# A change to a kernel

A Trainium2 kernel in Tile. Each change is traced through the code before it is run; then its result is given, and at the end why.

## The inputs

From the reference program:

~~~python
D_MODEL = 1024
BATCH = 1
SEQ = 256
DEPTH = 2
DEC_BATCH = 1
DEC_SEQ = 32
PAST_LEN = 512
CHUNK = 64
N_META = 16
H_RET = 4
DK_RET = D_MODEL // 8
DV_RET = 2 * DK_RET
H_SB = 8
D_SB = D_MODEL // 8
Q_BLOCK = 128
POOL_WINDOWS = (2, 4, 8, 16)
N_POOL_GROUPS = 4
D_POOL = D_MODEL
DG_POOL = D_POOL // N_POOL_GROUPS
POOL_BUF = max(POOL_WINDOWS) - 1
N_BRANCH = 3
D_BRANCH = D_MODEL
D_FF = ((8 * D_MODEL // 3 + 127) // 128) * 128
ROPE_BASE = 10000.0
LN_EPS = 1e-5
ALPHA = (2 * DEPTH) ** 0.25
BETA = (8 * DEPTH) ** -0.25
IN_SPLITS = (H_RET * DK_RET, H_RET * DK_RET, H_RET * DV_RET, H_RET * DV_RET,
             H_SB * D_SB, H_SB * D_SB, H_SB * D_SB, D_POOL, N_BRANCH * D_MODEL)
D_IN = sum(IN_SPLITS)
kernel_name = 'hybrid_retention_stickbreak_pool_stream'
_drawn_inputs = setup_inputs
def setup_inputs(seed: int = 0) -> dict:
    key = jax.random.key(seed)
    ks = jax.random.split(key, 20)
    f32 = jnp.float32
    nrm = lambda k, shape: jax.random.normal(k, shape, f32)
    return {
        'x_prompt': nrm(ks[0], (BATCH, SEQ, D_MODEL)),
        'x_sample': nrm(ks[1], (DEC_BATCH, DEC_SEQ, D_MODEL)),
        'cache_sb_k': nrm(ks[2], (DEPTH, DEC_BATCH, PAST_LEN, H_SB, D_SB)),
        'cache_sb_v': nrm(ks[3], (DEPTH, DEC_BATCH, PAST_LEN, H_SB, D_SB)),
        'state_ret': 0.5 * nrm(ks[4], (DEPTH, DEC_BATCH, H_RET, DK_RET, DV_RET)),
        'state_pool': nrm(ks[5], (DEPTH, DEC_BATCH, POOL_BUF, D_POOL)),
        'meta_tokens': nrm(ks[6], (N_META, D_MODEL)),
        'w_in': nrm(ks[7], (DEPTH, D_MODEL, D_IN)) * D_MODEL ** -0.5,
        'ret_norm_g': 1.0 + 0.1 * nrm(ks[8], (DEPTH, H_RET, DV_RET)),
        'pool_mix_w': nrm(ks[9], (DEPTH, N_POOL_GROUPS, DG_POOL, DG_POOL)) * DG_POOL ** -0.5,
        'pool_scale': 1.0 + 0.1 * nrm(ks[10], (DEPTH, D_POOL)),
        'w_branch': nrm(ks[11], (DEPTH, N_BRANCH, D_BRANCH, D_MODEL)) * (D_BRANCH ** -0.5 * BETA),
        'w_out': nrm(ks[12], (DEPTH, D_MODEL, D_MODEL)) * (D_MODEL ** -0.5 * BETA),
        'ffn1_up': nrm(ks[13], (DEPTH, D_MODEL, 2 * D_FF)) * D_MODEL ** -0.5,
        'ffn1_down': nrm(ks[14], (DEPTH, D_FF, D_MODEL)) * (D_FF ** -0.5 * BETA),
        'ffn2_up': nrm(ks[15], (DEPTH, D_MODEL, 2 * D_FF)) * D_MODEL ** -0.5,
        'ffn2_down': nrm(ks[16], (DEPTH, D_FF, D_MODEL)) * (D_FF ** -0.5 * BETA),
        'ln_g': 1.0 + 0.1 * nrm(ks[17], (DEPTH, 3, D_MODEL)),
        'ln_b': 0.02 * nrm(ks[18], (DEPTH, 3, D_MODEL)),
    }
def setup_inputs(seed=0):
    import zlib
    import numpy as np
    out = dict(_drawn_inputs(seed))
    spreads = {}
    factors = {'cache_sb_k': 7.931,
     'cache_sb_v': 3.026,
     'state_pool': 3.698,
     'ret_norm_g': 6.93,
     'pool_scale': 4.793}
    for name, (base, spread) in spreads.items():
        noise = np.random.default_rng([zlib.crc32(name.encode()), seed]).standard_normal(out[name].shape)
        drawn = base * np.exp(spread * noise) if base else spread * noise
        out[name] = jnp.asarray(drawn.astype(out[name].dtype))
    for name, factor in factors.items():
        out[name] = (out[name] * factor).astype(out[name].dtype)
    return out
~~~

## The kernel

This version passes the check below. Parts that the changes do not touch are left out, as marked.

~~~python
import math
from contextlib import ExitStack
import numpy as np
import concourse.bass as bass
import concourse.tile as tile
from concourse import mybir
from concourse._compat import with_exitstack
F32 = mybir.dt.float32
F32R = mybir.dt.float32r
AF = mybir.ActivationFunctionType
ALU = mybir.AluOpType
D = 1024
KD = 8
SEQ = 256
DEPTH = 2
SMP = 32
PAST = 512
META = 16
MP = META + SEQ
T = MP + SMP
HR = 4
DV = 256
HS = 8
POOLB = 15
DFF = 2816
KF = DFF // 128
EPS = 1e-5
ALPHA = (2 * DEPTH) ** 0.25
EPS_S = EPS / (ALPHA * ALPHA)
SCALE = 128.0 ** -0.5
TW = T + 2
UCHUNKS = 16
TPD = 8
NRAW = 5
AHEAD = 3
TPB = 8
NT_T = 16
LN_SET, SIG_SET = "natural_log_exp_and_others", "sigmoid_and_others"
NT_W = 7
def weight_tiles(l):
    out = []
    def chunk(name, pre, ks, n):
        for k in ks:
            out.append((name, pre, k, n))
    for j in range(KF):
        chunk("ffn1_up", (l,), range(KD), j)
        chunk("ffn1_up", (l,), range(KD), KF + j)
    for n in range(KD):
        chunk("ffn1_down", (l,), range(KF), n)
    for g in range(2):
        for base in (32, 40, 24):
            for i in range(4):
                chunk("w_in", (l,), range(KD), base + 4 * g + i)
    for n in range(24):
        chunk("w_in", (l,), range(KD), n)
    for n in range(KD):
        chunk("w_in", (l,), range(KD), 64 + n)
        chunk("w_branch", (l, 1), range(KD), n)
    for n in POOL_ORDER:
        chunk("w_in", (l,), range(KD), 48 + n)
    for n in range(KD):
        chunk("w_in", (l,), range(KD), 56 + n)
        chunk("w_branch", (l, 0), range(KD), n)
    for g in POOL_GROUPS:
        for n in range(2):
            chunk("pool_mix_w", (l, g), range(2), n)
    for n in range(KD):
        chunk("w_in", (l,), range(KD), 72 + n)
        chunk("w_branch", (l, 2), range(KD), n)
    for n in range(KD):
        chunk("w_out", (l,), range(KD), n)
    for j in range(KF):
        chunk("ffn2_up", (l,), range(KD), j)
        chunk("ffn2_up", (l,), range(KD), KF + j)
    for n in range(KD):
        chunk("ffn2_down", (l,), range(KF), n)
    return out
POOL_GROUPS = (3, 2, 1, 0)
POOL_ORDER = tuple(2 * g + i for g in POOL_GROUPS for i in range(2))
def tables():
    t = {}
    t["ident"] = np.eye(128, dtype=np.float32)
    t["ones"] = np.full((128, 128), 1.0 / 1024, np.float32)
    i = np.arange(128)
    low = (i[None, :] < i[:, None]).astype(np.float32)
    t["low"] = low
    d1 = np.zeros((128, 416), np.float32)
    d1[:, 16:144] = 1 - low
    d1[:, 288:416] = 1 - low
    t["d1p"] = d1
    r = np.arange(128) % 32
    c = np.arange(32)
    vn = (c[None, :] < r[:, None]).astype(np.float32)
    cm = np.arange(16)
    vm = ((cm[None, :] < r[:, None]) & (r[:, None] < 16)).astype(np.float32)
    vis = np.concatenate([vn, vm], 1)
    t["vis"] = vis
    d1s = np.zeros((128, 560), np.float32)
    d1s[:, 512:] = 1 - vis
    t["d1s"] = d1s
    half = 64
    inv = np.float32(10000.0) ** (-np.arange(half, dtype=np.float32) / np.float32(half))
    pos = np.concatenate([np.arange(MP), META + PAST + np.arange(SMP)]).astype(np.float32)
    ang = (inv[:, None].astype(np.float32) * pos[None, :]).astype(np.float32)
    cos = np.cos(ang).astype(np.float32)
    sin = np.sin(ang).astype(np.float32)
    cos2 = np.concatenate([cos, cos], 0)
# ... lines 108 to 119 left out
        same = (np.arange(48)[None, :] < 16) == (np.arange(48)[:, None] < 16)
# ... lines 121 to 132 left out
    t["eps"] = np.stack([np.full(128, EPS_S), np.full(128, EPS)], 1).astype(np.float32)
    return t, [float(np.exp(lg[h] * 32.0)) for h in range(HR)]
TABLES, GAMMA32 = tables()
TAB_OFF = {}
# ... lines 137 to 140 left out
TAB_W = _o
VEC_RG, VEC_PS = 96, 112
VEC_W = 128
@with_exitstack
def trunk(ctx, tc, xT, wts, kc_d, vc_d, s0_d, sp_d, vec_d, tab_d, y_d, kv_d, ret_d, pool_d):
    nc = tc.nc
    PSUM = bass.MemoryType.PSUM
    const = ctx.enter_context(tc.tile_pool(name="const", bufs=1))
    quad = ctx.enter_context(tc.tile_pool(name="quad", bufs=21))
    wraw = ctx.enter_context(tc.tile_pool(name="wraw", bufs=NRAW))
    whl = ctx.enter_context(tc.tile_pool(name="whl", bufs=4))
    tmp = ctx.enter_context(tc.tile_pool(name="tmp", bufs=2))
    psd = ctx.enter_context(tc.tile_pool(name="psd", bufs=3, space=PSUM))
    psa = ctx.enter_context(tc.tile_pool(name="psa", bufs=5, space=PSUM))
    V, A, G, PE, SP = nc.vector, nc.scalar, nc.gpsimd, nc.tensor, nc.sync
    def newquad(name, dt=F32):
        return quad.tile([128, 4, TW], dt, tag="q", name=name)
    def pair(name):
        return [newquad(f"{name}{i}") for i in range(2)]
    def pair_r(name):
        return ([newquad(f"{name}h{i}", F32R) for i in range(2)],
                [newquad(f"{name}l{i}", F32R) for i in range(2)])
    def t304(name, dt=F32):
        return tmp.tile([128, T], dt, tag="t", name=name, bufs=NT_T)
    def t560(name, dt=F32):
        return tmp.tile([128, 560], dt, tag="w", name=name, bufs=NT_W)
    def pa():
        return psa.tile([128, 512], F32, tag="a", name="pa")
    def tt(e, out, a, b, op):
        e.tensor_tensor(out=out, in0=a, in1=b, op=op)
    def stt(e, out, a, s, b, op0, op1):
        e.scalar_tensor_tensor(out=out, in0=a, scalar=s, in1=b, op0=op0, op1=op1)
    def act(out, in_, f=AF.Copy, **kw):
        A.activation(out, in_, f, **kw)
    tab = const.tile([128, TAB_W], F32, name="tab")
    vec = const.tile([128, VEC_W], F32, name="vec")
    onesr = const.tile([128, 2, 128], F32R, name="onesr")
    def TB(k):
        o, s = TAB_OFF[k]
        ap = tab[:, o:o + int(np.prod(s))]
        if len(s) == 2:
            ap = ap.rearrange("p (a b) -> p a b", a=s[0])
        return ap
    ident = TB("ident")
    ntiles = wts.shape[0] * TPD
    raws, his, los = {}, {}, {}
    state = {"raw": 0, "blk": 0, "pos": 0}
    def fetch(i):
        if i < wts.shape[0]:
            raws[i] = wraw.tile([128, TPD * 128], F32, tag="raw", name="raw")
            SP.dma_start(out=raws[i], in_=wts[i])
    def prep_hi(b):
        if b * TPB < ntiles:
            hi = whl.tile([128, TPB * 128], F32R, tag="hi", name="whi", bufs=AHEAD + 2)
            act(hi, raws[b])
            his[b] = hi
    def prep_lo(b):
        if b * TPB < ntiles:
            lo = whl.tile([128, TPB * 128], F32R, tag="lo", name="wlo", bufs=AHEAD + 1)
            tt(V, lo, raws[b], his[b].bitcast(F32), ALU.subtract)
            los[b] = lo
            raws.pop(b)
            fetch(b + NRAW)
    def begin(h, hl):
        A.preload_act_table_set(SIG_SET)
        raws[0] = wraw.tile([128, TPD * 128], F32, tag="raw", name="raw")
        parts = ((0, 2), (2, 4), (4, 8))
        for a, b in parts:
            q = slice(a % 4, a % 4 + b - a)
            SP.dma_start(out=raws[0][:, a * 128:b * 128], in_=wts[0, :, a * 128:b * 128])
            SP.dma_start(out=h[a // 4][:, q, 0:T], in_=xT[a // 4, :, q])
        for i in range(1, NRAW):
            fetch(i)
        hi = whl.tile([128, TPB * 128], F32R, tag="hi", name="whi", bufs=AHEAD + 2)
        lo = whl.tile([128, TPB * 128], F32R, tag="lo", name="wlo", bufs=AHEAD + 1)
        for a, b in parts:
            p = slice(a * 128, b * 128)
            act(hi[:, p], raws[0][:, p])
            tt(V, lo[:, p], raws[0][:, p], hi[:, p].bitcast(F32), ALU.subtract)
            for n in range(a, b):
                split(hl[0][n // 4][:, n % 4, 0:T], hl[1][n // 4][:, n % 4, 0:T], h[n // 4][:, n % 4, 0:T])
        his[0], los[0] = hi, lo
        raws.pop(0)
        fetch(NRAW)
        prep_hi(1)
        state["blk"] = 1
    def wtile():
        p = state["pos"]
        state["pos"] += 1
        b = p // TPB
        while state["blk"] <= b + AHEAD:
            prep_hi(state["blk"] + 1)
            prep_lo(state["blk"])
            state["blk"] += 1
        his.pop(b - 1, None)
        los.pop(b - 1, None)
        hi, lo = his[b], los[b]
        o = (p % TPB) * 128
        return hi[:, o:o + 128], lo[:, o:o + 128]
    side = []
    def pump(n=2):
        for g in list(side[:n]):
            try:
                next(g)
            except StopIteration:
                side.remove(g)
    def drain():
        while side:
            pump(2)
    later = []
    def defer(n, fn):
        later.append([n, fn])
    def flush_later():
        for e in list(later):
            later.remove(e)
            e[1]()
    def tick():
        for e in list(later):
            e[0] -= 1
            if e[0] <= 0:
                later.remove(e)
                e[1]()
    stages = []
    def start(gen):
        try:
            next(gen)
            stages.append(gen)
        except StopIteration:
            pass
    def advance():
        for g in list(stages):
            try:
                next(g)
            except StopIteration:
                stages.remove(g)
    def settle():
        while stages:
            advance()
    def dense(xs, c0, c1=T, pool=None, nside=2):
        pump(nside)
        tick()
        ps = pa() if pool == "a" else psd.tile([128, 512], F32, tag="d", name="pd")
        n = len(xs)
        o = ps[:, c0:c1]
        for k, (xh, xl) in enumerate(xs):
            wh, wl = wtile()
            PE.matmul(o, wh, xh[:, c0:c1], start=(k == 0), stop=False)
            PE.matmul(o, wh, xl[:, c0:c1], start=False, stop=False)
            PE.matmul(o, wl, xh[:, c0:c1], start=False, stop=(k == n - 1))
        advance()
        return ps
    def hl_list(hl, n):
        return [(hl[0][k // 4][:, k % 4], hl[1][k // 4][:, k % 4]) for k in range(n)]
    def split(hi, lo, src, e=None):
        act(hi, src)
        tt(e or V, lo, src, hi.bitcast(F32), ALU.subtract)
    def rstd0(y, var, eps_i):
        act(y, var, AF.Ln, bias=TB("eps")[:, eps_i:eps_i + 1])
        act(y, y, AF.Exp, scale=-0.5)
    def rstd1(y, t, var, eps_i):
        tt(V, t, y, y, ALU.mult)
        stt(V, t, var, (EPS_S, EPS)[eps_i], t, ALU.add, ALU.mult)
        V.tensor_scalar(out=t, in0=t, scalar1=-0.5, scalar2=1.5, op0=ALU.mult, op1=ALU.add)
        tt(V, y, y, t, ALU.mult)
    def copy_to(dst, x, b):
        if b is None:
            act(dst, x)
        else:
            act(dst, x, AF.Identity, bias=b)
    def sigmoid_to(dst, x, b):
        if b is None:
            act(dst, x, AF.Sigmoid)
        else:
            act(dst, x, AF.Sigmoid, bias=b)
    def mul_to(dst, x, b, y):
        if b is None:
            tt(V, dst, y, x, ALU.mult)
        else:
            stt(V, dst, x, b, y, ALU.add, ALU.mult)
    def split_t(x):
        n = x.shape[-1]
        hi, lo = t304("st_hi", F32R)[:, 0:n], t304("st_lo", F32R)[:, 0:n]
        split(hi, lo, x)
        return hi, lo
    def mean(i, parts, c):
        p = pa()
        PE.matmul(p[:, c], onesr[:, i], parts[0], start=True, stop=False)
        PE.matmul(p[:, c], onesr[:, i], parts[1], start=False, stop=True)
        return p
    class Norm:
        def __init__(self, h, c0, gi, final=False):
            self.h, self.c0, self.gi, self.final = h, c0, gi, final
            self.c = slice(c0, T)
            self.gb = vec[:, gi * 16:gi * 16 + 16].rearrange("p (n t) -> p n t", t=2)
            self.s, self.q, self.ready = t304("lns"), t304("lnq"), False
            A.preload_act_table_set(LN_SET)
            self.pending, self.used = [], 0
            if not final:
                self.un = pair_r("un")
                for i in range(2):
                    gb = self.gb[:, 4 * i:4 * i + 4]
                    hi, lo = self.un[0][i][:, :, T:TW], self.un[1][i][:, :, T:TW]
                    act(hi, gb)
                    tt(V, lo, gb, hi.bitcast(F32), ALU.subtract)
        def r(self, n):
            return self.h[n // 4][:, n % 4, self.c]
        def chunk(self, n, ps, scale):
            c, r = self.c, self.r(n)
            stt(V, r, ps[:, c], scale, r, ALU.mult, ALU.add)
            if n == 1:
                self.s0 = t304("ln0", F32R)
                tt(G, self.s0[:, c], self.r(0), r, ALU.add)
            elif n == 2:
                p = pa()
                PE.matmul(p[:, c], onesr[:, 0], self.s0[:, c], start=True, stop=True)
                self.piv = t304("lnp")
                act(self.piv[:, c], p[:, c])
            elif n == 3:
                for i in range(4, KD):
                    tt(G, self.r(i), self.r(i), self.piv[:, c], ALU.subtract)
            for i in {3: (0, 1), 4: (2, 3, 4)}.get(n, (n,) if n > 4 else ()):
                start(self.centre(i))
        def centre(self, n):
            c, r = self.c, self.r(n)
            e = V if n >= 6 else G
            if n < 4:
                tt(V, r, r, self.piv[:, c], ALU.subtract)
            if not self.final:
                hi, lo, g = self.un[0][n // 4][:, n % 4, c], self.un[1][n // 4][:, n % 4, c], self.gb[:, n, 0:1]
                act(hi, r, AF.Copy, scale=g)
            sq = t304("sq") if n else self.q
            act(sq[:, c], r, AF.Square)
            if self.final and n == KD - 1:
                self.sq = sq
                return
            if n == 1:
                tt(e, self.s[:, c], self.r(0), r, ALU.add)
# ... lines 378 to 380 left out
            if not self.final:
                stt(V, lo, r, g, hi.bitcast(F32), ALU.mult, ALU.subtract)
            if n:
                tt(e, self.q[:, c], self.q[:, c], sq[:, c], ALU.add)
        def stats(self, p1, p2):
            c = self.c
            self.nm, self.var, self.rs, self.rt = t304("lnn"), t304("lnv"), t304("rs_y"), t304("rs_t")
            nm, v = self.nm[:, c], self.var[:, c]
            act(v, p1[:, c], AF.Square)
            V.tensor_scalar(out=nm, in0=p1[:, c], scalar1=-1.0, scalar2=None, op0=ALU.mult)
            tt(V, v, p2[:, c], v, ALU.subtract)
            rstd0(self.rs[:, c], v, 0)
            if not self.final:
                A.preload_act_table_set(SIG_SET)
        def newton(self):
            c = self.c
            rstd1(self.rs[:, c], self.rt[:, c], self.var[:, c], 0)
        def run(self):
            c = self.c
            parts = [split_t(x[:, c]) for x in (self.s, self.q)]
            yield
            self.stats(*[mean(1, p, c) for p in parts])
            yield
            self.newton()
            self.ready = True
            self.hl = pair_r("hn")
            yield
            yield
            for n in range(KD + 2):
                if n < KD:
                    self.scale(n)
                if 1 <= n <= KD:
                    r, gb = self.r(n - 1), self.gb[:, n - 1]
                    act(r, r, AF.Identity, scale=gb[:, 0:1], bias=gb[:, 1:2])
                    act(self.hl[0][(n - 1) // 4][:, (n - 1) % 4, self.c], r)
                if n >= 2:
                    i, j = (n - 2) // 4, (n - 2) % 4
                    hi, lo = self.hl[0][i][:, j, self.c], self.hl[1][i][:, j, self.c]
                    tt(V, lo, self.r(n - 2), hi.bitcast(F32), ALU.subtract)
                yield
        def scale(self, n):
            r = self.r(n)
            tt(G, r, r, self.nm[:, self.c], ALU.add)
            tt(G, r, r, self.rs[:, self.c], ALU.mult)
        def finish(self):
            c = self.c
            p1, p2 = pa(), pa()
            one = TB("ones")
            PE.matmul(p1[:, c], one, self.s[:, c], start=True, stop=False)
            PE.matmul(p2[:, c], one, self.q[:, c], start=True, stop=False)
            PE.matmul(p1[:, c], one, self.r(KD - 1), start=False, stop=True)
            PE.matmul(p2[:, c], one, self.sq[:, c], start=False, stop=True)
            self.stats(p1, p2)
            for n in range(KD):
                tt(G if n in (2, 5) else V, self.r(n), self.r(n), self.nm[:, c], ALU.add)
            self.newton()
            for n in range(KD):
                r, gb = self.r(n), self.gb[:, n]
                tt(G if n in (3, 5) else V, r, r, self.rs[:, c], ALU.mult)
                if n in (1, 6, 7):
                    V.tensor_scalar(out=r, in0=r, scalar1=gb[:, 0:1], scalar2=gb[:, 1:2], op0=ALU.mult, op1=ALU.add)
                else:
                    act(r, r, AF.Identity, scale=gb[:, 0:1], bias=gb[:, 1:2])
                if n % 2:
                    m = n % 4 - 1
                    SP.dma_start(out=y_d[n // 4, :, m:m + 2], in_=self.h[n // 4][:, m:m + 2, META:T])
        def value(self, ps, c0):
            c = slice(c0, T)
            cc = tmp.tile([128, 2], F32, tag="cc", name="cc", bufs=7)
            V.tensor_copy(cc, ps[:, T:TW])
            t = t304("un")
            stt(V, t[:, c], self.nm[:, c], cc[:, 0:1], ps[:, c], ALU.mult, ALU.add)
            tt(G, t[:, c], t[:, c], self.rs[:, c], ALU.mult)
            return t, cc[:, 1:2]
        def dense(self, c0, epi):
            i = self.used
            self.used += 1
            if i >= UCHUNKS:
                ps = dense(hl_list(self.hl, KD), c0)
                start(epi(ps, None))
                return
            ps = dense(hl_list(self.un, KD), c0, TW, pool="a" if i in (3, 4, 5) else None)
            if i == 0:
                self.gen = self.run()
                side.insert(0, self.gen)
            self.pending.append((ps, c0, epi))
            if i == UCHUNKS - 1:
                while self.gen in side:
                    pump(1)
            k = 0
            while self.ready and self.pending and (k < 2 or i == UCHUNKS - 1):
                p, o, e = self.pending.pop(0)
                start(e(*self.value(p, o)))
                k += 1
    class Plain:
        def __init__(self, hl):
            self.hl = hl
        def dense(self, c0, epi):
            start(epi(dense(hl_list(self.hl, KD), c0), None))
    def ffn(h, src, gi, c0, final):
        c = slice(c0, T)
        nq = (KF + 3) // 4
        sh = [newquad(f"sh{i}", F32R) for i in range(nq)]
        sl = [newquad(f"sl{i}", F32R) for i in range(nq)]
        def gate(box):
            def epi(x, b):
                sg = t304("sg")
                if b is not None:
                    yield
                sigmoid_to(sg[:, c], x[:, c], b)
                if b is not None:
                    yield
                mul_to(sg[:, c], x[:, c], b, sg[:, c])
                box.append(sg)
            return epi
        def up(box, j):
            def epi(x, b):
                if b is not None:
                    yield
                    yield
                sg = box.pop()
                mul_to(sg[:, c], x[:, c], b, sg[:, c])
                hi, lo = sh[j // 4][:, j % 4, c], sl[j // 4][:, j % 4, c]
                act(hi, sg[:, c])
                yield
                tt(G if b is None else V, lo, sg[:, c], hi.bitcast(F32), ALU.subtract)
            return epi
        for j in range(KF):
            box = []
            src.dense(c0, gate(box))
            src.dense(c0, up(box, j))
        settle()
        ss = [(sh[k // 4][:, k % 4], sl[k // 4][:, k % 4]) for k in range(KF)]
        nrm = Norm(h, c0, gi, final)
        for n in range(KD):
            pr = dense(ss, c0)
            nrm.chunk(n, pr, 0.5 / ALPHA)
        settle()
        return nrm
    def sb_load(l, g):
        kc = [newquad("kc") for _ in range(2)]
        vc = [newquad("vc") for _ in range(2)]
        for i in range(2):
            SP.dma_start(out=kc[i].rearrange("p a b -> p (a b)")[:, 0:1024], in_=kc_d[l, 2 * g + i])
            SP.dma_start(out=vc[i].rearrange("p a b -> p (a b)")[:, 0:1024], in_=vc_d[l, 2 * g + i])
        return kc, vc
    def flat(q):
        return q.rearrange("p a b -> p (a b)")
    def vt_of(vt, i):
        return flat(vt[i // 2])[:, (i % 2) * 512:(i % 2) * 512 + 512]
    def v_transposes(vs, i, vt):
        p = pa()
        src = vs[:, i]
        PE.transpose(p[:, 0:128], src[:, 16:144], ident)
        PE.transpose(p[:, 128:256], src[:, 144:272], ident)
        PE.transpose(p[0:32, 256:384], src[:, 0:32], ident)
        PE.transpose(p[0:32, 384:512], src[:, 272:304], ident)
        o = vt_of(vt, i)
        act(o[:, 0:256], p[:, 0:256])
        V.tensor_copy(o[0:32, 256:512], p[0:32, 256:512])
    def sb_sample(c0, ks, qs, kc, vc, vt, oh, ol):
        meta = c0 == 0
        W = 560 if meta else 544
        pz, pn = pa(), pa()
        for i in range(4):
            PE.matmul(pz[32 * i:32 * i + 32, :], qs[:, i, 272:304],
                      flat(kc[i // 2])[:, (i % 2) * 512:(i % 2) * 512 + 512], start=True, stop=True)
        for i in range(4):
            PE.matmul(pn[32 * i:32 * i + 32, 0:32], qs[:, i, 272:304], ks[:, i, 272:304], start=True, stop=True)
            if meta:
                PE.matmul(pn[32 * i:32 * i + 32, 32:48], qs[:, i, 0:32], ks[:, i, 0:16], start=True, stop=True)
        X = t560("X")
        Y = t560("Y")
# ... lines 554 to 559 left out
        V.tensor_tensor_scan(out=rev(X), data0=rev(X), data1=rev(TB("d1s")), initial=1.0,
                             op0=ALU.mult, op1=ALU.max)
        tt(V, Y[:, 0:W - 1], Y[:, 0:W - 1], X[:, 1:W], ALU.mult)
        yield
        p = pa()
        p2 = pa()
        for k in range(4):
            PE.transpose(p[:, k * 128:k * 128 + 128], Y[:, k * 128:k * 128 + 128], ident)
# ... lines 568 to 576 left out
        yield
        po = pa()
        for k in range(5):
            for i in range(4):
                r = slice(32 * i, 32 * i + 32)
                if k < 4:
                    w = wt[:, k * 128 + 32 * i:k * 128 + 32 * i + 32]
                    v = flat(vc[i // 2])[:, (i % 2) * 512 + k * 128:(i % 2) * 512 + k * 128 + 128]
                else:
                    w, v = wn[0:32, r], vt_of(vt, i)[0:32, 384:512]
                PE.matmul(po[r, 0:128], w, v, start=(k == 0), stop=(k == 4))
# ... lines 588 to 596 left out
        yield
        p = pa()
        for k in range(n):
            PE.transpose(p[:, k * 128:k * 128 + 128], ot[:, k * 128:k * 128 + 128], ident)
# ... lines 601 to 604 left out
    def sb_prompt(ks, qs, vt, i, oh, ol):
        pz = pa()
        PE.matmul(pz[:, 0:144], qs[:, i, 16:144], ks[:, i, 0:144], start=True, stop=True)
        PE.matmul(pz[:, 144:416], qs[:, i, 144:272], ks[:, i, 0:272], start=True, stop=True)
        X = t560("X")
        Y = t560("Y")
        W = 416
# ... lines 612 to 616 left out
        V.tensor_tensor_scan(out=rev(X), data0=rev(X), data1=rev(TB("d1p")), initial=1.0,
                             op0=ALU.mult, op1=ALU.max)
        tt(V, Y[:, 0:W - 1], Y[:, 0:W - 1], X[:, 1:W], ALU.mult)
        yield
        p, p2 = pa(), pa()
        PE.transpose(p[:, 0:128], Y[:, 16:144], ident)
        PE.transpose(p[:, 128:256], Y[:, 160:288], ident)
# ... lines 624 to 630 left out
        yield
        po = pa()
        v = vt_of(vt, i)
        PE.matmul(po[:, 0:256], v[:, 0:128], wt[:, 0:256], start=True, stop=False)
        PE.matmul(po[:, 128:256], v[:, 128:256], wt[:, 256:384], start=False, stop=False)
        PE.matmul(po[:, 0:256], v[0:16, 256:384], wm[0:16, 0:256], start=False, stop=True)
        split(oh[:, i, 16:272], ol[:, i, 16:272], po[:, 0:256])
    def rotary(dst, c0, scale=None):
        def epi(ps, b):
            c = slice(c0, T)
            cos, sin = TB("rot")[:, 0, c], TB("rot")[:, 1, c]
            t = t304("rt")
            for o, a, r in ((dst[:, c], ps[:, c], cos), (t[0:64, c], ps[64:128, c], sin[64:128]),
                            (t[64:128, c], ps[0:64, c], sin[0:64])):
                if scale is None:
                    tt(V, o, a, r, ALU.mult)
                else:
                    stt(V, o, a, scale, r, ALU.mult, ALU.mult)
            tt(G, dst[:, c], dst[:, c], t[:, c], ALU.add)
            yield
        return epi
    def vr_transposes(vr, j, vt):
        p = pa()
        src = vr[j // 4][:, j % 4]
        PE.transpose(p[:, 0:128], src[:, 0:128], ident)
        PE.transpose(p[:, 128:256], src[:, 128:256], ident)
        PE.transpose(p[0:48, 256:384], src[:, 256:304], ident)
        h, e = j // 2, j % 2
        hi, lo = [flat(vt[k][h // 2])[:, (h % 2) * 512:(h % 2) * 512 + 512]
                  .rearrange("p (a b) -> p a b", a=2)[:, :, e * 128:e * 128 + 128] for k in range(2)]
        split(hi, lo, p[:, 0:256].rearrange("p (a b) -> p a b", a=2))
        V.tensor_copy(flat(vt[2])[0:48, j * 128:j * 128 + 128], p[0:48, 256:384])
    def ret_head(l, c0, h, qr, kr, vt, s0, od, var):
        vh, vl = [flat(vt[k][h // 2])[:, (h % 2) * 512:(h % 2) * 512 + 512] for k in range(2)]
        vc = flat(vt[2])[0:48, h * 256:h * 256 + 256]
        p, pk = pa(), pa()
        q, k = qr[:, h], kr[:, h]
        PE.matmul(p[:, c0:272], k[:, 0:128], q[:, c0:272], start=True, stop=True)
# ... lines 669 to 683 left out
        qd = tmp.tile([128, SMP], F32, tag="qd", name="qd")
# ... lines 685 to 687 left out
        xbh, xbl = t304("xbh", F32R)[:, 0:272], t304("xbl", F32R)[:, 0:272]
        a = slice(c0, 400)
        act(xah[:, a], xa[:, a])
        act(xbh, xb)
        tt(V, xal[:, a], xa[:, a], xah[:, a].bitcast(F32), ALU.subtract)
        tt(V, xbl, xb, xbh.bitcast(F32), ALU.subtract)
        yield
        o = od[h // 2]
        st = t560("st")
        for e in range(2):
            po = pa()
            s = slice(128 * e, 128 * e + 128)
            s2 = slice(256 + 128 * e, 384 + 128 * e)
            for i, (w, x) in enumerate(((vh, xah), (vh, xal), (vl, xah))):
                PE.matmul(po[:, a], w[:, s], x[:, a], start=(i == 0), stop=False)
            PE.matmul(po[:, 400:432], flat(s0)[:, h * 256 + 128 * e:h * 256 + 128 * e + 128], qd,
                      start=False, stop=False)
            for w, x in ((vh, xbh), (vh, xbl), (vl, xbh)):
                PE.matmul(po[:, 128:400], w[:, s2], x, start=False, stop=False)
            PE.matmul(po[:, 256:432], vc[:, s], xc[0:48, 0:176], start=False, stop=True)
            act(o[:, 2 * (h % 2) + e, c0:272], po[:, c0:272])
            act(o[:, 2 * (h % 2) + e, 272:304], po[:, 400:432])
            V.tensor_copy(st[:, s], po[:, 272:400])
        pst = pa()
        PE.matmul(pst[:, 0:256], xc[0:48, 176:304], vc, start=True, stop=True)
        stt(V, st[:, 256:512], flat(s0)[:, h * 256:h * 256 + 256], GAMMA32[h], pst[:, 0:256], ALU.mult, ALU.add)
        G.dma_start(out=ret_d[l, h], in_=st[:, 0:512])
        c = slice(c0, T)
        o0, o1 = o[:, 2 * (h % 2), c], o[:, 2 * (h % 2) + 1, c]
        sm = t304("rsm")
# ... lines 718 to 720 left out
        pm = mean(0, sm, c)
        tt(V, o0, o0, pm[:, c], ALU.subtract)
        tt(V, o1, o1, pm[:, c], ALU.subtract)
        s0q, s1q = t304("sq"), t304("sq")
        act(s0q[:, c], o0, AF.Square)
# ... lines 726 to 732 left out
    def ret_finish(c0, od, var, gs, oh, ol):
        c = slice(c0, T)
        y = newquad("rsy")
        t = newquad("rst")
# ... lines 737 to 740 left out
        for k in range(2):
            b = slice(2 * k, 2 * k + 2)
            rstd1(y[:, b, c], t[:, b, c], var[:, b, c], 1)
            yield
            last = None
            for j in [*range(4 * k, 4 * k + 4), None]:
# ... lines 747 to 752 left out
                if last:
                    tt(V, last[0], last[1], last[2].bitcast(F32), ALU.subtract)
                last = (lo, o, hi)
                yield
    def inter(a, b):
        gens = [a, b]
        while gens:
            for g in list(gens):
                try:
                    next(g)
                except StopIteration:
                    gens.remove(g)
            yield
    def ret_all(l, c0, qr, kr, vtr, s0, od, var, gs, rh, rl):
        for k in range(2):
            yield from inter(*[ret_head(l, c0, 2 * k + i, qr, kr, vtr, s0, od, var) for i in range(2)])
        for i in range(2):
            rh.append(newquad("rh", F32R))
            rl.append(newquad("rl", F32R))
        yield from ret_finish(c0, od, var, gs, rh, rl)
    def pool_chunk(l, n, ps, sp, pl, ph, plo, np_, c0):
# ... lines 774 to 785 left out
        lo = 0
# ... lines 787 to 791 left out
        if c0 == 0:
            tt(G, src[:, 16:32], src[:, 16:32], TB("corr")[:, g], ALU.mult)
        pd = t304("pd")
        def rest():
            stt(V, pd[:, c0:272], src[:, 16 + c0:288], 1.0 / w, u[:, 16 + c0:288], ALU.mult, ALU.subtract)
            stt(V, pd[:, 272:304], src[:, 304:336], 1.0 / w, u[:, 304:336], ALU.mult, ALU.subtract)
            c = slice(c0, T)
            split(ph[n // 4][:, n % 4, c], plo[n // 4][:, n % 4, c], pd[:, c])
        defer(3, rest)
    def branch(b, hl, br, c0, mix, mhl):
        c = slice(c0, T)
        bs = hl_list(br, KD)
        def fin(n, gt, pp):
            m = mix[n // 4][:, n % 4, c]
            if b == 1:
                tt(V, m, gt[:, c], pp[:, c], ALU.mult)
                return
            tt(V, gt[:, c], gt[:, c], pp[:, c], ALU.mult)
            late = mhl is not None and n == KD - 1
            if not late:
                yield
            tt(V if late else G, m, m, gt[:, c], ALU.add)
            if mhl is not None:
                if not late:
# ... lines 816 to 818 left out
                if not late:
                    yield
                tt(V, lo, m, hi.bitcast(F32), ALU.subtract)
        for n in range(KD):
            pg = dense(hl, c0)
            gt = t304("gt")
            act(gt[:, c], pg[:, c], AF.Sigmoid)
            start(fin(n, gt, dense(bs, c0)))
    with tc.manual_schedule():
        h, hl = pair("x"), pair_r("x")
        begin(h, hl)
        defer(6, lambda: SP.dma_start(out=vec, in_=vec_d))
        defer(9, lambda: SP.dma_start(out=tab, in_=tab_d))
        G.memset(onesr[:, 0].bitcast(F32), 1.0 / 256)
        G.memset(onesr[:, 1].bitcast(F32), 1.0 / 1024)
        src = Plain(hl)
        for l in range(DEPTH):
            last = l == DEPTH - 1
            c0 = META if last else 0
            c = slice(c0, T)
            nrm = ffn(h, src, l * 3, 0, False)
            oh, ol = [], []
            for g in range(2):
                kc, vc = sb_load(l, g)
                ks, vs, qs = newquad("ks"), newquad("vs"), newquad("qs")
                vt = [newquad("vt") for _ in range(2)]
                def k_epi(i, ks=ks, g=g):
                    def epi(x, b):
                        if b is not None:
                            yield
                        copy_to(ks[:, i, 0:T], x[:, 0:T], b)
                        if i == 3:
                            defer(3, lambda: SP.dma_start(out=kv_d[l, 0, g], in_=ks[:, :, 0:T]))
                    return epi
                def v_epi(i, vs=vs, vt=vt, g=g):
                    def epi(x, b):
                        if b is not None:
                            yield
                        copy_to(vs[:, i, 0:T], x[:, 0:T], b)
                        defer(2, lambda: v_transposes(vs, i, vt))
                        if i == 3:
                            defer(3, lambda: SP.dma_start(out=kv_d[l, 1, g], in_=vs[:, :, 0:T]))
                    return epi
                def q_epi(i, qs=qs):
                    def epi(x, b):
                        if b is not None:
                            yield
                        copy_to(qs[:, i, c], x[:, c], b)
                    return epi
                for i in range(4):
                    nrm.dense(0, k_epi(i))
                for i in range(4):
                    nrm.dense(0, v_epi(i))
                for i in range(4):
                    nrm.dense(c0, q_epi(i))
                oh.append(newquad("oh", F32R))
                ol.append(newquad("ol", F32R))
                def sb_tasks(g=g, ks=ks, qs=qs, kc=kc, vc=vc, vt=vt):
                    settle()
                    side.append(sb_sample(c0, ks, qs, kc, vc, vt, oh[g], ol[g]))
                    for i in range(4):
                        side.append(sb_prompt(ks, qs, vt, i, oh[g], ol[g]))
                defer(4 - 3 * g, sb_tasks)
            xs = hl_list(nrm.hl, KD)
            qr, kr = newquad("qr"), newquad("kr")
            for i in range(HR):
# ... lines 885 to 890 left out
            s0 = newquad("s0")
            SP.dma_start(out=flat(s0)[:, 0:1024], in_=s0_d[l])
            for j in range(KD):
                p = dense(xs, 0)
                act(vr[j // 4][:, j % 4, 0:T], p[:, 0:T])
                defer(2, lambda j=j: vr_transposes(vr, j, vtr))
            gs = pair("gs")
            for j in range(KD):
                p = dense(xs, c0)
                sg = t304("sg")
                act(sg[:, c], p[:, c], AF.Sigmoid)
# ... lines 902 to 906 left out
            rh, rl = [], []
            side.append(ret_all(l, c0, qr, kr, vtr, s0, od, var, gs, rh, rl))
            mix = pair("mix")
            branch(1, xs, (oh, ol), c0, mix, None)
            settle()
            sp = tmp.tile([128, 8, 16], F32, tag="spool", name="spool", bufs=1)
            SP.dma_start(out=sp, in_=sp_d[l])
            np_ = tmp.tile([128, 2, 8, POOLB], F32, tag="npool", name="npool", bufs=1)
            ph, plo = pair_r("pl")
            for n in POOL_ORDER:
                p = dense(xs, 0)
                pool_chunk(l, n, p, sp, None, ph, plo, np_, c0)
            defer(4, lambda np_=np_: SP.dma_start(out=pool_d[l], in_=np_))
            drain()
            branch(0, xs, (rh, rl), c0, mix, None)
            oph, opl = pair_r("op")
            for g in POOL_GROUPS:
# ... lines 924 to 944 left out
def kernel(**inputs):
# ... lines 946 to 949 left out
    xT = x.T.reshape(2, 4, 128, T).transpose(0, 2, 1, 3)
    tiles = [t for l in range(DEPTH) for t in weight_tiles(l)]
    wts = np.empty((len(tiles) // TPD, 128, TPD, 128), np.float32)
    for i, (name, pre, k, n) in enumerate(tiles):
        wts[i // TPD, :, i % TPD] = a[name][pre][k * 128:k * 128 + 128, n * 128:n * 128 + 128]
    wts = wts.reshape(len(tiles) // TPD, 128, TPD * 128)
# ... lines 956 to 970 left out
    args = [nc.dram_tensor(k, v.shape, mybir.dt.from_np(v.dtype), kind="ExternalInput").ap()
            for k, v in arrays.items()]
    args += [nc.dram_tensor(k, s, F32, kind="ExternalOutput").ap() for k, s in outs.items()]
# ... lines 974 to 985 left out
~~~

## The check

Each version is built for the chip and then run in the instruction-level simulator with its race detector on. The run must end, and the outputs must be finite and agree with the reference within bounds. A version can fail by a data race, a semaphore race, a deadlock, NaN or inf, wrong values, a read of memory that it has not written, or a refusal by the build. The simulator fills memory that was never written with NaN and refuses most reads of bytes that still belong to an earlier tile. Tile gives a tile its slot at its first write; tiles of one tag take their slots in the order in which the code first writes them, while other ready work may be reordered; a deadlock over slots is found when the kernel is built.

## Change 1, to the kernel above

~~~diff
--- before.py
+++ after.py
@@ -37,20 +37,25 @@
 NT_T = 16
 LN_SET, SIG_SET = "natural_log_exp_and_others", "sigmoid_and_others"
 NT_W = 7
+LEAD, LEAD_K = 3, (range(0, 6), range(6, KD))
+FIRST, FIRST_K = 2, (range(0, 2), range(2, 4), range(4, KD))
 def weight_tiles(l):
     out = []
     def chunk(name, pre, ks, n):
         for k in ks:
             out.append((name, pre, k, n))
-    for j in range(KF):
-        chunk("ffn1_up", (l,), range(KD), j)
-        chunk("ffn1_up", (l,), range(KD), KF + j)
+    def product(name, ns, first=False):
+        n, parts = (FIRST, FIRST_K) if first else (LEAD, LEAD_K)
+        for ks in parts:
+            for i in ns[:n]:
+                chunk(name, (l,), ks, i)
+        for i in ns[n:]:
+            chunk(name, (l,), range(KD), i)
+    ups = [i for j in range(KF) for i in (j, KF + j)]
+    product("ffn1_up", ups, l == 0)
     for n in range(KD):
         chunk("ffn1_down", (l,), range(KF), n)
-    for g in range(2):
-        for base in (32, 40, 24):
-            for i in range(4):
-                chunk("w_in", (l,), range(KD), base + 4 * g + i)
+    product("w_in", [base + 4 * g + i for g in range(2) for base in (32, 40, 24) for i in range(4)])
     for n in range(24):
         chunk("w_in", (l,), range(KD), n)
     for n in range(KD):
@@ -69,9 +74,7 @@
         chunk("w_branch", (l, 2), range(KD), n)
     for n in range(KD):
         chunk("w_out", (l,), range(KD), n)
-    for j in range(KF):
-        chunk("ffn2_up", (l,), range(KD), j)
-        chunk("ffn2_up", (l,), range(KD), KF + j)
+    product("ffn2_up", ups)
     for n in range(KD):
         chunk("ffn2_down", (l,), range(KF), n)
     return out
@@ -203,27 +206,30 @@
             fetch(b + NRAW)
     def begin(h, hl):
         A.preload_act_table_set(SIG_SET)
-        raws[0] = wraw.tile([128, TPD * 128], F32, tag="raw", name="raw")
-        parts = ((0, 2), (2, 4), (4, 8))
-        for a, b in parts:
-            q = slice(a % 4, a % 4 + b - a)
-            SP.dma_start(out=raws[0][:, a * 128:b * 128], in_=wts[0, :, a * 128:b * 128])
-            SP.dma_start(out=h[a // 4][:, q, 0:T], in_=xT[a // 4, :, q])
-        for i in range(1, NRAW):
+        for i in range(2):
+            raws[i] = wraw.tile([128, TPD * 128], F32, tag="raw", name="raw")
+        parts = ((0, 0, 2, (0, 2)), (0, 2, 4, None), (0, 4, 8, (2, 4)), (1, 0, 4, (4, 6)), (1, 4, 8, (6, 8)))
+        for i, a, b, x in parts:
+            SP.dma_start(out=raws[i][:, a * 128:b * 128], in_=wts[i, :, a * 128:b * 128])
+            if x:
+                q = slice(x[0] % 4, x[0] % 4 + 2)
+                SP.dma_start(out=h[x[0] // 4][:, q, 0:T], in_=xT[x[0] // 4, :, q])
+        for i in range(2, NRAW):
             fetch(i)
-        hi = whl.tile([128, TPB * 128], F32R, tag="hi", name="whi", bufs=AHEAD + 2)
-        lo = whl.tile([128, TPB * 128], F32R, tag="lo", name="wlo", bufs=AHEAD + 1)
-        for a, b in parts:
+        for i in range(2):
+            his[i] = whl.tile([128, TPB * 128], F32R, tag="hi", name="whi", bufs=AHEAD + 2)
+            los[i] = whl.tile([128, TPB * 128], F32R, tag="lo", name="wlo", bufs=AHEAD + 1)
+        for i, a, b, x in parts:
             p = slice(a * 128, b * 128)
-            act(hi[:, p], raws[0][:, p])
-            tt(V, lo[:, p], raws[0][:, p], hi[:, p].bitcast(F32), ALU.subtract)
-            for n in range(a, b):
+            act(his[i][:, p], raws[i][:, p])
+            tt(V, los[i][:, p], raws[i][:, p], his[i][:, p].bitcast(F32), ALU.subtract)
+            for n in range(*(x or (0, 0))):
                 split(hl[0][n // 4][:, n % 4, 0:T], hl[1][n // 4][:, n % 4, 0:T], h[n // 4][:, n % 4, 0:T])
-        his[0], los[0] = hi, lo
-        raws.pop(0)
-        fetch(NRAW)
-        prep_hi(1)
-        state["blk"] = 1
+        for i in range(2):
+            raws.pop(i)
+            fetch(NRAW + i)
+        prep_hi(2)
+        state["blk"] = 2
     def wtile():
         p = state["pos"]
         state["pos"] += 1
@@ -289,6 +295,25 @@
             PE.matmul(o, wl, xh[:, c0:c1], start=False, stop=(k == n - 1))
         advance()
         return ps
+    def dense_lead(specs, parts, between=None):
+        out = []
+        for p, ks in enumerate(parts):
+            for i, (xs, c0, c1, pool) in enumerate(specs):
+                if p == 0:
+                    pump(2)
+                    tick()
+                    out.append(pa() if pool == "a" else psd.tile([128, 512], F32, tag="d", name="pd"))
+                o = out[i][:, c0:c1]
+                for k in ks:
+                    (xh, xl), (wh, wl) = xs[k], wtile()
+                    PE.matmul(o, wh, xh[:, c0:c1], start=(k == 0), stop=False)
+                    PE.matmul(o, wh, xl[:, c0:c1], start=False, stop=False)
+                    PE.matmul(o, wl, xh[:, c0:c1], start=False, stop=(k == len(xs) - 1))
+                if p == len(parts) - 1:
+                    advance()
+            if p == 0 and between:
+                between()
+        return out
     def hl_list(hl, n):
         return [(hl[0][k // 4][:, k % 4], hl[1][k // 4][:, k % 4]) for k in range(n)]
     def split(hi, lo, src, e=None):
@@ -334,7 +359,7 @@
             self.gb = vec[:, gi * 16:gi * 16 + 16].rearrange("p (n t) -> p n t", t=2)
             self.s, self.q, self.ready = t304("lns"), t304("lnq"), False
             A.preload_act_table_set(LN_SET)
-            self.pending, self.used = [], 0
+            self.pending, self.lead, self.used = [], [], 0
             if not final:
                 self.un = pair_r("un")
                 for i in range(2):
@@ -452,6 +477,9 @@
             stt(V, t[:, c], self.nm[:, c], cc[:, 0:1], ps[:, c], ALU.mult, ALU.add)
             tt(G, t[:, c], t[:, c], self.rs[:, c], ALU.mult)
             return t, cc[:, 1:2]
+        def begin(self):
+            self.gen = self.run()
+            next(self.gen)
         def dense(self, c0, epi):
             i = self.used
             self.used += 1
@@ -459,10 +487,15 @@
                 ps = dense(hl_list(self.hl, KD), c0)
                 start(epi(ps, None))
                 return
+            if i < LEAD:
+                self.lead.append((c0, epi))
+                if i == LEAD - 1:
+                    specs = [(hl_list(self.un, KD), o, TW, None) for o, _ in self.lead]
+                    self.pending += [(p, o, e) for p, (o, e) in zip(dense_lead(specs, LEAD_K, self.begin), self.lead)]
+                    next(self.gen)
+                    side.insert(0, self.gen)
+                return
             ps = dense(hl_list(self.un, KD), c0, TW, pool="a" if i in (3, 4, 5) else None)
-            if i == 0:
-                self.gen = self.run()
-                side.insert(0, self.gen)
             self.pending.append((ps, c0, epi))
             if i == UCHUNKS - 1:
                 while self.gen in side:
@@ -474,8 +507,15 @@
                 k += 1
     class Plain:
         def __init__(self, hl):
-            self.hl = hl
+            self.hl, self.lead = hl, []
         def dense(self, c0, epi):
+            if len(self.lead) < FIRST:
+                self.lead.append(epi)
+                if len(self.lead) == FIRST:
+                    specs = [(hl_list(self.hl, KD), c0, T, None)] * FIRST
+                    for p, e in zip(dense_lead(specs, FIRST_K), self.lead):
+                        start(e(p, None))
+                return
             start(epi(dense(hl_list(self.hl, KD), c0), None))
     def ffn(h, src, gi, c0, final):
         c = slice(c0, T)
~~~

### Trace

1. The diff in order.
- Constants: `LEAD, LEAD_K` = 3, (0..5, 6..7). `FIRST, FIRST_K` = 2, (0..1, 2..3, 4..7).
- `weight_tiles`: `product` reorders the DRAM weight stream for `ffn1_up`, the 24 stick-breaking `w_in` chunks and `ffn2_up`.
- `begin`: weight blocks 0 and 1 are both prepared in pieces (tags `raw`, `hi`, `lo`), and `blk` starts at 2.
- `dense_lead`: several accumulation groups are interleaved by k range, on tag `d`.
- `Norm`: a `lead` list and a method `begin`. The first three products are gathered, and the generator is stepped by hand.
- `Plain`: the first two products are gathered.

2. Does the host order match the consumption order in layer 0? `product(..., first=True)` emits n0 k0,1 (tiles 0,1), n22 k0,1 (2,3), n0 k2,3 (4,5), n22 k2,3 (6,7), n0 k4..7 (8..11), n22 k4..7 (12..15). `dense_lead` loops over parts, then specs, then ks, calling `wtile()` each time, which is the same sequence. From tile 16 the stream is n1, n23, ... with full k, as `dense` consumes it. `ups` is (j, KF+j), matching the gate and up calls. They agree.

3. The norm-fed streams. `ffn1_up` in layer 1, `w_in` in both layers and `ffn2_up` in both are built with `LEAD_K`: 3x6 tiles, then 3x2, which is 24 in all. In the w_in list, g=0 and base 32 come first, so the lead holds 32, 33, 34. The kernel's first calls are `nrm.dense(0, k_epi(i))` for i = 0, 1, 2, and i = 3 then takes chunk 35. For the ffn, the lead is gate 0, up 0, gate 1. Tile totals are unchanged, so the division by TPD is too. The source switch after layer 0 and the second norm lie in lines left out; the printed `src` argument and the `l == 0` flag are consistent with them.

4. Weight rings at start-up. `raw` has 5 slots. Blocks 0 and 1 are first written by the part DMAs, then 2, 3, 4 by `fetch`. All readers of blocks 0 and 1 are written before `raws.pop(i)` and `fetch(NRAW + i)`, so block 5 takes block 0's slot and block 6 takes block 1's, each behind finished readers. Could the SP queue block itself? `fetch(5)` waits on ACT and V work that needs only DMAs issued earlier on SP, so no cycle forms.

5. `hi` has 5 slots and `lo` has 4. `begin` writes hi 0, 1, 2 and lo 0, 1. The first `wtile` has b=0 and runs while `blk <= 3`: hi 3, lo 2, fetch 7; then hi 4, lo 3, fetch 8; `blk` = 4. Live are hi 0..4 (5) and lo 0..3 (4), exactly the slots. At b=1 hi 5 and lo 4 take the slots of block 0, whose matmuls all precede. A middle trip has the same shape: the lead crosses block edges, but each tile is used directly after its `wtile()`, so a popped block is never needed again. Nothing overruns.

6. Coverage in `begin`. Raw 0 columns come as 0:2, 2:4, 4:8 and raw 1 as 0:4, 4:8. The x pieces (0,2), (2,4), (4,6), (6,8) give slices 0:2 and 2:4 of h[0], then of h[1]. Each `act`/`tt` pair covers the same column ranges, and `range(*(0, 0))` is empty for the part without x. All eight x chunks are split before the first matmul. No byte that is read is left unwritten.

7. PSUM groups. Can an interleaved `start=True` clear another open group's bits? The Trainium skill's PSUM page says such a clear covers the bank's written quadrants and only that bank. Each `psd` tile is 512 fp32, one 2 KiB bank, and `psd` has 3. The lead of three uses three different banks. Start is at k=0 in part 0 and stop at k=7 in the last part, once per group; the widest output is 306 columns. The groups stay apart.

8. Is a `d` slot available for the third lead tile? Earlier `d` tiles are the down-projection or `w_out` results, read by the `stt` in `nrm.chunk` before the lead is written. In the lead, nothing else asks for tag `d`: `mean` takes tag `a`. Product 3, 4, 5 go to tag `a` by the unchanged condition. After product 3 `ready` holds and two pending results are evacuated, two more after product 4, so product 6 finds free `d` slots. No slot cycle appears.

9. Generator timing. Formerly step 1 of `run` came at product 1's pump, step 2 at product 2's, and newton at product 3's. Now `self.begin` gives step 1 after part 0, `next(self.gen)` gives step 2 after the lead, and insertion into `side` gives newton at product 3's pump. From there the counts coincide, so `hn` pairs and `t304` tiles are requested in the same order. The loop at product 15 still ensures that the generator is drained.

10. Could `self.begin` read `s` and `q` before they are complete? It runs before any `advance()` of the lead. In `ffn`, `settle()` ends all `centre` stages before `Norm` is returned. For the branch norm the settling line is left out, but part 1 and the old product 0 both read `lo` of chunk 7, which `centre` writes in the same step as the last `q` addition. Parts of `centre` are left out around the `s` addition; the printed order puts it ahead of that `lo`. In the printed code the question closes.

11. Deferred work. Each lead product still calls `pump(2)` and `tick()` once, in a bunch. `vec` at tick 6 and `tab` at tick 9 arrive well before the norm after 44 products. sb_tasks is registered after product 11 and is untouched by the bunching.

12. `Plain` epilogues. Both have b = None. `start(gate)` runs through sigmoid, product and `box.append` without a yield, then `start(up)` pops the box and yields after `act(hi, ...)`. Its `lo` follows at the next `advance()`. The box is shared by both, since j=0 supplies exactly the two lead calls. With a norm source, `pending` holds (p, o, e) in call order, and gate is always started before its up; the up pops after two yields, the gate appends after two advances and is earlier in `stages`. The relation is the same as for any later pair.

13. Operands: the matmuls take the same F32R slices and columns; `un` columns T:TW are written in `Norm.__init__`. `xs[k]` is a pair as before, and the two `begin` names live in different scopes. Summation order inside each group is still k = 0..7, so values are unchanged.

14. Weighing. No fault was met. The riskiest new access is the three interleaved groups on the three `d` banks together with the hand-stepped `run`; the one-bank tile `psd.tile([128, 512], ...)` with `bufs=3`, and `settle()` ahead of the lead, close it. The forecast is that the version passes, with the remaining doubt in the lines left out around the branch norm.

Verdict before the run: it passes the check (chance of passing: 93 in 100).

### Result

The version passed the check. It also gave the right result on a Trainium2 chip.

## Why change 1 passed

A near version deadlocked:

~~~text
DeadlockException: Deadlock detected!
Tile hnl1_2573 (needed by I-2968, InstTensorTensor from kernel.py::173) is waiting for a slot of tag 'q' of pool 'quad' (bufs=21); all of that tag's slots are held by hnh0_2570, hnh1_2571, hnl0_2572, kc_2405, kc_2406, kc_2951, kc_2952, ks_2413, qs_2415, unh0_1662, unh1_1663, unl0_1664, unl1_1665, vc_2407, vc_2408, vc_2953, vc_2954, vt_2416, vt_2417, x0_81, x1_82.
Tile raw_2974 (needed by I-2975, InstDMACopy from kernel.py::194) is waiting for a slot of tag 'raw' (without tag= or offset=, a tile's tag is its name) of pool 'wraw' (bufs=5); all of that tag's slots are held by raw_2712, raw_2760, raw_2818, raw_2874, raw_2917.
[cut]
~~~

From that version to this one:

~~~diff
--- before.py
+++ after.py
@@ -493,4 +493,5 @@
                     specs = [(hl_list(self.un, KD), o, TW, None) for o, _ in self.lead]
                     self.pending += [(p, o, e) for p, (o, e) in zip(dense_lead(specs, LEAD_K, self.begin), self.lead)]
+                    next(self.gen)
                     side.insert(0, self.gen)
                 return
~~~

The fragile point is the pace of `run` against the 21 `quad` slots. Stepped by `self.begin`, then `next(self.gen)`, then one pump per product from product 3, it takes step i at product i for every i from 3. Steps 1 to 4 precede the loop, so step 11 is n = 6. That step first writes `hn` low tile 1 (`(n - 2) // 4` = 1) at product 11, the last before `sb_load(l, 1)`.

Without the second `next`, product 11 runs only step 10. The first write moves to product 12, behind the `kc` and `vc` loads of g = 1. The message fits. kc_2951, kc_2952, vc_2953 and vc_2954 hold slots with the four `un` tiles, three `hn` tiles and ten others, 21 in all, while hnl1_2573 waits at I-2968, an InstTensorTensor. That is `tt(V, lo, ...)`. Likely the Vector queue stops there, so later weight `lo` pieces are never made. The products through 15 that read `un` and the work that reads the old `kc` then cannot finish. The raw_2974 wait fits that stall.

The deciding rule is the stated one: a slot goes at first write, in code order within a tag. The step counts come from the code.

The trace in hindsight. The forecast was right. Step 9 decided it: it recounted the generator and found "newton at product 3's pump", which is exact. It stopped at "requested in the same order" and never carried the count to `hnl1` at product 11 or to the four loads of `sb_load(l, 1)`, so the slot margin was not examined. Step 14 names the hand-stepped `run` as a risk but closes it with PSUM banks and `settle()`, which do not bear on `quad`. Step 10 argues from part 1 reading `lo` of chunk 7. That holds although `self.begin` runs before part 1: no `advance()` comes between them, so `lo`, and with it `s` and `q`, must have been written before the lead. The pass settles the branch norm, which rested on left-out lines.

To carry over. When products are batched and a side generator is stepped by hand, count which product makes each first write of a shared-tag tile, and compare it with the next loads into that tag; one step late can turn a full pool into a deadlock.
